# A change to a kernel

A Trainium2 kernel in raw Bass. Each change is traced through the code before it is run; then its result is given, and at the end why.

## The inputs

From the reference program:

~~~python
D_MODEL = 1024
BATCH = 1
SEQ = 512
DEPTH = 1
CHUNK = 64
Q_BLOCK = 128
EPS = 1e-6
GLA_HEADS = 4
GLA_DK = D_MODEL // 2 // GLA_HEADS
GLA_DV = D_MODEL // GLA_HEADS
GLA_GATE_RANK = 16
GLA_GATE_TEMP = 16.0
DSA_HEADS = 8
DSA_HEAD_DIM = 128
IDX_HEADS = 8
IDX_DIM = 64
TOPK_MAX = 256
N_GROUPS = 4
EXPERTS_PER_GROUP = 8
N_EXPERTS = N_GROUPS * EXPERTS_PER_GROUP
TOP_K_EXPERTS = 2
EXPERT_HIDDEN = D_MODEL // 2
GLA_QK_W = GLA_HEADS * GLA_DK
GLA_V_W = GLA_HEADS * GLA_DV
DSA_W = DSA_HEADS * DSA_HEAD_DIM
IN_SPLITS = (GLA_QK_W, GLA_QK_W, GLA_V_W, GLA_GATE_RANK, GLA_V_W,
             DSA_W, DSA_W, DSA_W, IDX_HEADS * IDX_DIM, IDX_DIM, IDX_HEADS,
             D_MODEL, D_MODEL)
IN_WIDTH = sum(IN_SPLITS)
kernel_name = "hybrid_gla_dsa_hiermoe_block"
_drawn_inputs = setup_inputs
def setup_inputs(seed: int = 0) -> dict:
    key = jax.random.key(seed)
    ks = jax.random.split(key, 24)
    f32 = jnp.float32
    L, D, F = DEPTH, D_MODEL, EXPERT_HIDDEN
    def nrm(k, shape, scale):
        return jax.random.normal(k, shape, f32) * scale
    return {
        "x": nrm(ks[0], (BATCH, SEQ, D), 1.0),
        "norm1_g": 1.0 + nrm(ks[1], (L, D), 0.05),
        "w_in": nrm(ks[2], (L, D, IN_WIDTH), D ** -0.5),
        "gla_w_a2": nrm(ks[3], (L, GLA_GATE_RANK, GLA_QK_W), GLA_GATE_RANK ** -0.5),
        "gla_b_a": nrm(ks[4], (L, GLA_QK_W), 0.02),
        "gla_norm_g": 1.0 + nrm(ks[5], (L, GLA_DV), 0.05),
        "dsa_q_norm_g": 1.0 + nrm(ks[6], (L, DSA_HEAD_DIM), 0.05),
        "dsa_k_norm_g": 1.0 + nrm(ks[7], (L, DSA_HEAD_DIM), 0.05),
        "idx_k_ln_g": 1.0 + nrm(ks[8], (L, IDX_DIM), 0.05),
        "idx_k_ln_b": nrm(ks[9], (L, IDX_DIM), 0.02),
        "w_branch_gla": nrm(ks[10], (L, GLA_V_W, D), GLA_V_W ** -0.5),
        "w_branch_dsa": nrm(ks[11], (L, DSA_W, D), DSA_W ** -0.5),
        "w_out": nrm(ks[12], (L, D, D), D ** -0.5),
        "norm2_g": 1.0 + nrm(ks[13], (L, D), 0.05),
        "w_router_group": nrm(ks[14], (L, D, N_GROUPS), D ** -0.5),
        "b_router_group": nrm(ks[15], (L, N_GROUPS), 0.01),
        "w_router_expert": nrm(ks[16], (L, D, N_EXPERTS), D ** -0.5),
        "b_router_expert": nrm(ks[17], (L, N_EXPERTS), 0.01),
        "w_exp_gate": nrm(ks[18], (L, N_EXPERTS, D, F), D ** -0.5),
        "w_exp_up": nrm(ks[19], (L, N_EXPERTS, D, F), D ** -0.5),
        "w_exp_down": nrm(ks[20], (L, N_EXPERTS, F, D), F ** -0.5),
    }
def setup_inputs(seed=0):
    import zlib
    import numpy as np
    out = dict(_drawn_inputs(seed))
    spreads = {}
    factors = {'gla_b_a': 5.175,
     'dsa_q_norm_g': 3.841,
     'dsa_k_norm_g': 3.947,
     'idx_k_ln_b': 3.817,
     'b_router_group': 31.508,
     'b_router_expert': 5.509}
    for name, (base, spread) in spreads.items():
        noise = np.random.default_rng([zlib.crc32(name.encode()), seed]).standard_normal(out[name].shape)
        drawn = base * np.exp(spread * noise) if base else spread * noise
        out[name] = __import__('jax').numpy.asarray(drawn.astype(out[name].dtype))
    for name, factor in factors.items():
        out[name] = (out[name] * factor).astype(out[name].dtype)
    return out
~~~

## The kernel

This version passes the check below. Parts that the changes do not touch are left out, as marked.

~~~python
from contextlib import ExitStack
import numpy as np
import concourse.bass as bass
from concourse import mybir
ALU = mybir.AluOpType
ACT = mybir.ActivationFunctionType
F32 = mybir.dt.float32
F32R = mybir.dt.float32r
BF16 = mybir.dt.bfloat16
I32 = mybir.dt.int32
U32 = mybir.dt.uint32
AX = mybir.AxisListType.X
# ... lines 13 to 22 left out
PIECE = 4096
class Steps:
# ... lines 25 to 30 left out
    def settle(self, n=None):
        self.eng.wait_ge(self.sem, self.base + (self.n if n is None else n))
def encoder_block(nc, x, norm1_g, w_in, gla_w_a2, gla_b_a, gla_norm_g, dsa_q_norm_g, dsa_k_norm_g,
# ... lines 34 to 45 left out
    NE = w_router_expert.shape[2]
# ... lines 47 to 50 left out
    T = S // P
    K = D // P
# ... lines 53 to 73 left out
    wgd = w_exp_gate[0].rearrange("e (p k) f -> e p k f", k=K)
    wud = w_exp_up[0].rearrange("e (p k) f -> e p k f", k=K)
    wgd_first, wud_first = [w[0, 0:2].rearrange("e (k p) f -> e p k f", k=K) for w in (w_exp_gate, w_exp_up)]
    wdd = w_exp_down[0].rearrange("e (h p c) d -> e p h c d", h=2, c=2)
    with ExitStack() as ctx:
# ... lines 79 to 122 left out
        AT, BT = [piece(i).rearrange("p (k t) -> p k t", k=K) for i in (9, 10)]
        AT_lo, BT_lo = [piece_r(i).rearrange("p (k t) -> p k t", k=K) for i in (9, 10)]
        AT_hi, BT_hi = [piece_r(i).rearrange("p (k t) -> p k t", k=K) for i in (3, 4)]
# ... lines 126 to 160 left out
        R = len(ring)
        w_place = [piece(i).rearrange("p (k f) -> p k f", k=K) for i in ring]
# ... lines 163 to 166 left out
        def both_of(e):
            i, j = ring[2 * e % R], ring[(2 * e + 1) % R]
            a, b = min(i, j), max(i, j)
            both = arena[:, a * PIECE:(b + 1) * PIECE].rearrange("p (q w) -> p q w", w=PIECE)[:, ::(b - a), :]
            return both.rearrange("p q (k f) -> p q k f", k=K), int(i > j)
# ... lines 172 to 189 left out
        before = sb("before", [P, P], BF16)
# ... lines 191 to 250 left out
        names = """setup_done g1_loaded wsm_loaded small_loaded ms_ready xn_ready xT_ready hT_hi_ready hT_lo_ready
            wsm_hi_ready wsm_lo_ready whi_ready wlo_ready AT_hi_ready AT_lo_ready BT_hi_ready BT_lo_ready
# ... lines 253 to 260 left out
            gu_part y_ready y_hi_ready y_lo_ready pick_ready comb_ps x_added
# ... lines 262 to 268 left out
        w_loaded = [sem(f"w_loaded{i}") for i in range(8)]
        wgu_loaded = [sem(f"wgu_loaded{i}") for i in range(R)]
# ... lines 271 to 274 left out
        N_IQ, N_GQ, N_GK, N_GV, N_GR, N_Q, N_DV, N_SA, N_END = [
            4 * b for b in (B_IQ, B_GQ, B_GK, B_GV, B_GR, B_Q, B_DV, B_SA, B_END)]
        Q_P = N_END
        Q_END = Q_P + 2 * K
        def pair_places(pair):
            b, second = divmod(pair, 2)
            if b in (B_GK, B_GV + 1, B_GR + 1):
                return 2 * 3 + second, 2 * 4 + second
            if b == B_DV:
                return 2 * 10 + 1 - second, 2 * 8 + 1 - second
            if pair == 2 * B_SA:
                return 2 * 5 + 1, 2 * 8
            return 2 * 1 + second, 2 * 2 + second
# ... lines 288 to 296 left out
        def loaded_at(q):
            if q < Q_P:
                return q % 8, q // 8 + 1
            return 4 + q % 4, Q_P // 8 + (q - Q_P) // 4 + 1
        loads_behind, user = [], {}
        for q in range(Q_END):
            place = (pair_places(q // 2)[0], q % 2)
            loads_behind.append(freed_by(user[place]) if place in user else 0)
            user[place] = q
        split_behind = list(loads_behind)
        split_behind[N_DV:N_DV + 4] = [N_DV - 2, N_DV - 2, N_DV - 1, N_DV - 1]
        split_behind[N_SA:N_SA + 2] = [N_DV + 4, N_DV + 4]
        LATER = tuple(range(1, T))
        ADMITTED = slice(P, S)
        def split_through(n):
            upto = n
            while upto < min(n + 4, Q_END - 1) and split_behind[upto + 1] <= n:
                upto += 1
            return upto
        SETUP_EPS, SETUP_WSM, SETUP_IDENT, SETUP_ALL, SETUP_TOKENS = 1, 2, 3, 4, 5
        KI_MEAN, KI_CEN, KI_SQ, KI_VAR = 1, 2, 3, 4
        TILES = 2 * T
        COMB_BANKS = (2, 3, 6)
        COPIED = {3: 0, TILES - 1: 4}
        ADDED = [j for j in range(TILES) if j not in COPIED]
        def last_added(j):
            return TILES * (PAIRS_E - 1) + ADDED.index(j) + 1
        LOTS_FROM = 24
# ... lines 325 to 330 stand in the diff
            p, q = divmod(e, 2)
            if p == 0:
# ... lines 333 to 339 stand in the diff
        assert NE % 3 == 2 and NE % 2 == 0
        UNITS = H * T
        SMALL_DMAS = 9
        def first_rows_T(k):
            return bank[2 + k % 6][:, k // 6 * P:(k // 6 + 1) * P]
        def index_units(n):
            u = 4 * (n - N_GQ - 1)
            return range(max(u, 0), min(max(u + 4, 0), (T - 1) * IH))
        GATE_PASSES = 3 * 2 * K
        early = [2] + [1] * UNITS + [0]
        late = [1] + [1 if u % 5 in (1, 3) else 0 for u in range(1, UNITS + 2)]
        first_pass = [0]
        for u in range(UNITS + 2):
            first_pass.append(min(first_pass[-1] + early[u] + late[u], GATE_PASSES))
        assert first_pass[-1] == GATE_PASSES
        def gate_tiles(u):
            return [p // 3 for p in range(first_pass[u], first_pass[u + 1]) if p % 3 == 2]
        block = ctx.enter_context(nc.Block())
        @block.sync
        def _(sp):
            def load_quarter(q, src):
                sp.dma_start(quarter(w_raw, q), src).then_inc(w_loaded[loaded_at(q)[0]], 16)
            for t in LATER:
                sp.dma_start(x_sb[:, t, :], xd[:, t, :]).then_inc(x_loaded[t], 16)
            sp.dma_start(x_sb[:, 0, :], xd[:, 0, :]).then_inc(x_loaded[0], 16)
            load_quarter(0, wind[:, :, O_IQ:O_IQ + P])
            with nc.allow_non_contiguous_dma(reason="a few narrow columns, once"):
                sp.dma_start(g1c[:, :], norm1_g[0].rearrange("(k p) -> p k", p=P)).then_inc(s["g1_loaded"], 16)
            load_quarter(1, wind[:, :, O_IQ + P:O_IQ + 2 * P])
# ... lines 369 to 373 left out
            for q in range(2, 4):
                load_quarter(q, wind[:, :, O_IQ + q * P:O_IQ + (q + 1) * P])
# ... lines 376 to 388 left out
            def load_next(q):
# ... lines 390 to 396 left out
                load_quarter(q, wind[:, :, at:at + P])
# ... lines 398 to 403 left out
            for f in range(2):
                for i, src in enumerate((pad_, pbd_)):
                    sp.wait_ge(s["acc_ready"], freed_by(Q_P + 2 * f + i - 4))
                    load_quarter(Q_P + 2 * f + i, src[:, :, f * P:(f + 1) * P])
            sp.wait_ge(s["acc_ready"], N_END)
            for hf in range(2):
                sp.dma_start(wout_sb[hf], woutd[:, :, hf * BLK:(hf + 1) * BLK]).then_inc(s["wout_loaded"], 16)
            with sp.Fori(0, K // 2 - 1) as g:
                for j in range(2):
                    sp.wait_ge(s["f_ready"], g * 2 + (j + 1))
                    for i, src in enumerate((pad_, pbd_)):
                        load_quarter(Q_P + 2 * j + i, src[:, :, bass.ds(g * (2 * P) + (j + 2) * P, P)])
            def load_down(e):
                sp.dma_start(wdn[e % 3], wdd[e]).then_inc(wdn_loaded[e % 3], 16)
            def load_down_half(e, h, c=slice(0, 2)):
                sp.dma_start(wdn_half(e, h)[:, c, :], wdd[e][:, h, c, :]).then_inc(wdn_loaded[e % 3], 16)
            for e in range(2):
                load_down_half(e, 0)
                load_down_half(e + 3, 1)
            sp.wait_ge(s["f_ready"], K)
            def expert(dram, e):
                return dram[bass.ds(e, 1)].rearrange("e p k f -> p (e k) f")
            def expert_down(e):
                return wdd[bass.ds(e, 1)].rearrange("e p h c d -> p (e h) c d")
            sp.dma_start(x2, xd).then_inc(s["x_again"], 16)
            CHUNKS = slice(0, K), slice(0, K // 2), slice(K // 2, K)
            def load(u, ks=CHUNKS[0]):
                if u // 2 < 2:
                    src = wud_first if u % 2 else wgd_first
# ... lines 433 to 441 stand in the diff
            sp.wait_ge(wout_lo_ready[0], K)
            sp.wait_ge(s["low_mix_used"], 1)
            load(2)
            sp.wait_ge(s["x_out_ready"], T)
            load(3)
            sp.wait_ge(s["low_mix_used"], 2)
            load(4)
            sp.wait_ge(s["x_out_ready"], T + 2)
            load_down_half(2, 0)
            sp.wait_ge(s["x_out_ready"], T + 3)
            load_down_half(2, 1, slice(0, 1))
            sp.wait_ge(s["x_out_ready"], 2 * T)
            load(5)
            load_down_half(2, 1, slice(1, 2))
            load(6)
            sp.wait_ge(s["lg_ps"], T)
            load_down_half(1, 1)
            sp.wait_ge(s["xg_T"], 1)
            sp.wait_ge(s["idx_ps"], 1)
            load_down_half(0, 1)
            for i in range(3):
                sp.wait_ge(s["gu_part"], i + 1)
                load(R, slice(2 * i, 2 * i + 2))
                load(R + 1, slice(2 * i, 2 * i + 2))
            sp.wait_ge(s["gu_ready"], 1)
            load(R, slice(6, K))
            load(R + 1, slice(6, K))
            sp.wait_ge(s["gu_part"], 4)
            load(R + 2, CHUNKS[1])
            load(R + 3, CHUNKS[1])
            sp.wait_ge(s["gu_ready"], 2)
            load(R + 2, CHUNKS[2])
            load(R + 3, CHUNKS[2])
            for e in range(4, NE - 1):
                if e > 4:
                    sp.wait_ge(s["gu_ready"], e - 2)
                    if e < LOTS_FROM:
                        load(2 * e + 1)
# ... lines 480 to 487 stand in the diff
                if e < NE - 2:
                    sp.wait_ge(s["y_ready"], e - 2)
                    if e == 4:
# ... lines 491 to 502 stand in the diff
                sp.wait_ge(s["y_ready"], NE)
                with sp.Fori(0, n_more) as t:
                    e = sp.value_load(own_i[0:1, bass.ds(t, 1)], min_val=0, max_val=NE - 1)
                    sp.wait_ge(s["y_ready"], t + NE)
                    sp.dma_start(w_place[0], expert(wgd, e)).then_inc(s["m_w"], 16)
                    sp.dma_start(w_place[1], expert(wud, e)).then_inc(s["m_w"], 16)
                    sp.dma_start(wdn[0], expert_down(e))\
                        .then_inc(s["m_w"], 16)
            for j in ADDED:
                hf, t = divmod(j, T)
                sp.wait_ge(s["x_added"], last_added(j))
                sp.dma_start(outd[:, t, hf * BLK:(hf + 1) * BLK], x2[:, t, hf * BLK:(hf + 1) * BLK])\
                    .then_inc(s["out_stored"], 16)
            sp.wait_ge(s["out_stored"], 16 * TILES)
        @block.tensor
        def _(pe):
            mm, tr = nc.tensor.matmul, nc.tensor.transpose
            def begin(n):
                if n >= 2:
                    pe.wait_ge(acc_free[n % 2], n // 2)
            def feature_pass(n, i):
                if i == 0:
                    begin(n)
                    pe.wait_ge(s["whi_ready"], n + 1)
                if i == 2:
                    pe.wait_ge(s["wlo_ready"], n + 1)
                w, h = quarter(w_lo if i == 2 else w_hi, n), hT_lo if i == 1 else hT_hi
                cols = ADMITTED if n < N_GQ else slice(0, S)
# ... lines 531 to 538 left out
            def token_tile(n):
# ... lines 540 to 543 left out
                for h, w in ((hT_hi, hi), (hT_lo, hi), (hT_hi, lo)):
                    if w is lo:
                        pe.wait_ge(s["wlo_ready"], 4 * b + 4)
                    for k in range(K):
                        last = mm(bank[n % 2][:, :], h[:, k, t * P:(t + 1) * P], w[:, :, k, :],
                                  start=(w is hi and h is hT_hi and k == 0), stop=(w is lo and k == K - 1))
# ... lines 550 to 558 left out
            def first_tile(w, h, k):
                return mm(bank[0][:, ADMITTED], quarter(w, 0)[:, k, :], h[:, k, ADMITTED],
                          start=(w is w_hi and h is hT_hi and k == 0), stop=(w is w_lo and k == K - 1))
# ... lines 562 to 583 left out
            for w, h in ((wsm_hi, hT_hi), (wsm_lo, hT_hi), (wsm_hi, hT_lo)):
                for k in range(K):
                    last = mm(bank[6][0:SMALL, :], w[:, k, :], h[:, k, :],
                              start=(w is wsm_hi and h is hT_hi and k == 0), stop=(h is hT_lo and k == K - 1))
# ... lines 588 to 603 left out
            def index_logits(u):
                i, h = u // IH + 1, u % IH
                n, half = (i + 1) * P, slice(h % 2 * ID, h % 2 * ID + ID)
# ... lines 607 to 651 left out
            def pair_kv(t, two):
# ... lines 653 to 659 left out
                for h in (2 * two, 2 * two + 1):
                    for c in range(2):
                        rows = slice(c * CHUNK, (c + 1) * CHUNK)
# ... lines 663 to 666 left out
            def pair_out(t):
# ... lines 668 to 670 left out
                for h in range(GH):
                    for c in range(2):
                        rows = slice(c * CHUNK, (c + 1) * CHUNK)
# ... lines 674 to 736 left out
            def branch_pass(f, i, part):
                src_hi, src_lo, which = ((AT_hi, AT_lo, "AT"), (BT_hi, BT_lo, "BT"))[i]
                q = Q_P + 2 * f + i
                place = Q_P + 2 * (f % 2) + i
# ... lines 741 to 814 left out
            PASSES = (HIGH, LOW_MIX, LOW_W), (LOW_MIX, LOW_W, HIGH)
            def out_pass(n, i, ks):
                hf, t = divmod(n, T)
                m, w = ((mix_hi, wout_hi[hf]), (mix_lo, wout_hi[hf]), (mix_hi, wout_lo[hf]))[i]
                first, last_one = i == PASSES[hf][0], i == PASSES[hf][-1]
                if n >= 4 and first:
# ... lines 821 to 823 left out
                for k in ks:
                    if t == 0 and first:
# ... lines 826 to 830 left out
                    last = mm(bank[4 + n % 4][:, :], m[:, k, t, :], w[:, k, :],
                              start=(first and k == 0), stop=(last_one and k == K - 1))
# ... lines 833 to 857 left out
            def first_rows(t, ks=range(K)):
# ... lines 859 to 862 left out
                if t == 0:
                    pe.wait_ge(s["x2_ready"], 2 * T if K - 1 in ks else T + 1)
                for k in ks:
# ... lines 866 to 873 left out
            router_logits(T - 1, 1)
            ranks(T - 2)
            first_rows(0, range(4, K))
            first_rows(1)
            first_rows(T - 2, range(4))
            ranks(T - 1)
            first_rows(T - 2, range(4, K))
            for j in range(T):
                last = mm(bank[3][:, 0:NE], ones_b[:, :], mask_b[:, j, :],
                          start=(j == 0), stop=(j == T - 1))
            last.then_inc(s["counts_ready"], 1)
            first_rows(T - 1)
            pe.wait_ge(s["placed"], T)
            for t in range(T):
                tokens_of_slots(t)
            def slot_scales():
                pe.wait_ge(s["rsg_ready"], 1)
                for t in range(T):
                    for k in range(TOP_E):
                        for half in range(2):
                            last = mm(bank[2][half * WIDE:(half + 1) * WIDE, 0:2 * NE], in_slot[:, t, k, :],
                                      rsg[:, k, t].rearrange("p v e -> p (v e)"),
                                      start=(t == 0 and k == 0), stop=(t == T - 1 and k == TOP_E - 1))
                last.then_inc(s["slot_sc_ps"], 1)
            def gather_transposes(b, done, ks=range(K)):
                for k in ks:
                    last = tr(bank[4 + k // 4 * 3][:, k % 4 * P:(k % 4 + 1) * P],
# ... lines 901 to 912 stand in the diff
                last.then_inc(done, 1)
            def hidden_transposes(done):
                for c in range(2):
                    last = tr(bank[5][:, c * P:(c + 1) * P], hid.rearrange("p (q c) -> p c q", c=2)[:, c, :], ident[:, :])
                last.then_inc(done, 1)
            def down(onto, halves, q, done):
                for k in range(F // P):
                    for hf in range(2):
                        half = (hf + q) % 2
                        last = mm(onto[half * WIDE:(half + 1) * WIDE, :], hidT[:, k % 2, k // 2, :],
                                  halves[k // 2][:, k % 2, hf * 512:(hf + 1) * 512], start=(k == 0), stop=(k == F // P - 1))
                last.then_inc(done, 1)
            def combine_tile(onto, picked, hi, lo, t, done):
                mm(onto, picked[:, t * P:(t + 1) * P], hi, start=True, stop=False)
                mm(onto, picked[:, t * P:(t + 1) * P], lo, start=False, stop=True).then_inc(done, 1)
            def combine(tiles):
                for c in tiles:
                    p, j = divmod(c, TILES)
                    hf, t = divmod(j, T)
                    if t == 0:
                        pe.wait_ge(s["pick_ready"], 2 * p + hf + 1)
                        pe.wait_ge(s["y_lo_ready"], 4 * p + 4 if hf else 4 * p + 3)
                    if c >= 3:
                        pe.wait_ge(s["x_added"], c - 2)
                    combine_tile(bank[COMB_BANKS[c % 3]][:, :], pick[hf], y_hi[p % 2][hf], y_lo[p % 2][hf], t, s["comb_ps"])
            def combine_last():
                p = PAIRS_E - 1
                pe.wait_ge(s["x_added"], TILES * p)
                for j, b in COPIED.items():
                    hf, t = divmod(j, T)
                    mm(bank[b][:, :], ident[:, :], x2[:, t, hf * BLK:(hf + 1) * BLK], start=True, stop=False)
                for j in range(TILES):
                    hf, t = divmod(j, T)
                    if t == 0:
                        pe.wait_ge(s["pick_ready"], 2 * p + hf + 1)
                        pe.wait_ge(s["y_lo_ready"], 4 * p + 4 if hf else 4 * p + 3)
                    b = COPIED[j] if j in COPIED else COMB_BANKS[ADDED.index(j) % 3]
                    if j not in COPIED and ADDED.index(j) >= 3:
                        pe.wait_ge(s["x_added"], last_added(ADDED[ADDED.index(j) - 3]))
                    cols = slice(t * P, (t + 1) * P)
                    mm(bank[b][:, :], pick[hf][:, cols], y_hi[p % 2][hf], start=j not in COPIED, stop=False)
                    mm(bank[b][:, :], pick[hf][:, cols], y_lo[p % 2][hf], start=False, stop=True)\
                        .then_inc(s["comb_ps"], 1)
            def product(e):
                gate, up = 2 * e, 2 * e + 1
                up_loaded = wgu_loaded[up % R], wgu_loads(up)
                pe.wait_ge(wgu_loaded[gate % R], wgu_loads(gate))
                if e < LOTS_FROM:
# ... lines 961 to 967 stand in the diff
                gather_transposes(p % 2, s["xg_T"], ks)
            def transposes_of(e):
                pe.wait_ge(s["hid_ready"], e + 1)
                hidden_transposes(s["hidT_ps"])
            def down_of(e):
                pe.wait_ge(s["hidT_ready"], e + 1)
                pe.wait_ge(wdn_loaded[e % 3], wdn_loads(e))
                if e >= 1 and y_bank(e) is bank[1]:
                    pe.wait_ge(s["y_lo_ready"], 2 * e)
                down(y_bank(e), [wdn_half(e, h) for h in range(2)], e % 2, s["y_ready"])
            product(0)
            slot_scales()
            product(1)
            for e in range(2):
                transposes_of(e)
                next_rows(1, range(e * K // 2, (e + 1) * K // 2))
# ... lines 984 to 996 stand in the diff
                combine(third)
            n_more = pe.value_load(own_i[0:1, MORE:MORE + 1], min_val=0, max_val=MORE)
            with pe.If(n_more > 0):
                pe.wait_ge(s["x_added"], TILES * (PAIRS_E - 1))
                pe.wait_ge(s["y_lo_ready"], 2 * NE)
                with pe.Fori(0, n_more) as t:
                    pe.wait_ge(s["m_xg"], t * 16 + 16)
                    gather_transposes(0, s["xg_T"])
                    pe.wait_ge(s["m_w"], t * 48 + 48)
                    pe.wait_ge(s["he_ready"], t + (NE + 1))
                    gate_up(bank[0], both_of(0)[0], 0, s["gu_ready"])
                    pe.wait_ge(s["hid_ready"], t + (NE + 1))
                    hidden_transposes(s["hidT_ps"])
                    pe.wait_ge(s["hidT_ready"], t + (NE + 1))
                    down(bank[1], [wdn[0][:, h] for h in range(2)], 0, s["y_ready"])
                    pe.wait_ge(s["y_lo_ready"], t * 2 + (2 * NE + 2))
                    pe.wait_ge(s["m_pick"], t * 2 + 2)
                    for j in range(TILES):
                        hf, i = divmod(j, T)
                        if j >= 3:
                            pe.wait_ge(s["m_added"], t * TILES + (j - 2))
                        combine_tile(bank[COMB_BANKS[j % 3]][:, :], m_pick[hf], y_hi[0][hf], y_lo[0][hf], i, s["m_comb"])
                    pe.wait_ge(s["m_added"], t * TILES + TILES)
            combine_last()
        @block.scalar
        def _(act):
# ... lines 1023 to 1035 left out
            done = [1]
            def split_hi(upto):
                while done[0] <= min(upto, Q_END - 1):
                    q = done[0]
                    act.wait_ge(w_loaded[loaded_at(q)[0]], 16 * loaded_at(q)[1])
# ... lines 1041 to 1043 left out
                    done[0] += 1
# ... lines 1045 to 1074 left out
            def evict_tokens(n, first, dst, func=ACT.Copy):
                half, t = divmod(n - first, T)
# ... lines 1077 to 1119 left out
            def evict_out(t, hf):
                act.wait_ge(s["oT_ready"], 2 * t + hf + 1)
                A(AT[:, 4 * hf:4 * hf + 4, t * P:(t + 1) * P],
# ... lines 1123 to 1149 left out
                evict_tokens(n, N_DV, dv)
                if n == N_DV:
                    root(2 * H - 1)
                if n in (N_DV + 1, N_DV + 2):
                    evict_out(T - 1, n - N_DV - 1)
            def gate_tile(n):
                before_tile(N_SA + n)
                act.wait_ge(s["acc_ready"], N_SA + n + 1)
                A(gates[n // K][:, n % K], by_token_tile(bank[n % 2][:, :]), ACT.Exp, scale=-1.0)\
                    .then_inc(acc_free[n % 2], 1)
            def hi_of(dst, src, k, done_):
                A(dst[:, k], src[:, k], ACT.Copy).then_inc(s[done_], 1)
            act.wait_ge(s["AT_ready"], 2 * T)
            for u in range(UNITS + 2):
                if u < UNITS:
                    n = (u % T + 1) * P
                    act.wait_ge(s["lmax_ready"], u + 1)
                    A(prob[u % 3][:, 0:n], prob[u % 3][:, 0:n], ACT.Exp, bias=nmx[:, u:u + 1],
                      scale=float(HD) ** -0.5, accum_out=psm[:, u:u + 1]).then_inc(s["prob_ready"], 1)
                if u >= 2:
                    v = u - 2
                    n = (v % T + 1) * P
                    act.wait_ge(s["pT_ready"], v + 1)
                    if v >= 3:
                        act.wait_ge(s["av_done"], v - 2)
                    A(probT[v % 3][:, 0:n], bank[4 + v % 2][:, 0:n], ACT.Copy).then_inc(s["pT_evicted"], 1)
                    if v % T == 0 and v >= T:
# ... lines 1177 to 1186 stand in the diff
            act.wait_ge(s["av_done"], UNITS)
            A(BT[:, H - 1, :], bank[6 + (H - 1) % 2][:, :], ACT.Copy).then_inc(s["BT_ready"], 1)
            act.wait_ge(s["BT_ready"], H)
            hi_of(BT_hi, BT, H - 1, "BT_hi_ready")
            split_hi(Q_P + 3)
            for f in range(K):
                split_hi(Q_P + 2 * f + 5)
                if f >= 1:
                    act.wait_ge(s["mix_ready"], f)
                    hi_of(mix_hi, mixT, f - 1, "mix_hi_ready")
            act.wait_ge(s["AT_used"], 1)
            for hf in range(2):
                act.wait_ge(s["wout_loaded"], 16 * (hf + 1))
                for k in range(K):
                    hi_of(wout_hi[hf], wout_sb[hf], k, "wout_hi_ready")
                if hf == 0:
                    act.wait_ge(s["f_ready"], K)
                    act.wait_ge(s["mix_ready"], K)
                    hi_of(mix_hi, mixT, K - 1, "mix_hi_ready")
            rows = x2_rows.rearrange("(t p) d -> p t d", p=P)
            def mean_square_of_x2(t, hf):
                act.wait_ge(s["x2_ready"], T * hf + t + 1)
                if t or hf:
                    act.wait_ge(s["h2_ms"], T * hf + t + hf)
                A(squares, x2[:, t, hf * BLK:(hf + 1) * BLK], ACT.Square, scale=float(D) ** -0.5,
                  accum_out=(ms if hf else ms_first)[:, t:t + 1]).then_inc(s["h2_ms"], 1)
            def root_of_x2(t):
# ... lines 1214 to 1216 left out
                act.wait_ge(s["x2T_ps"], T * hf + t + 1)
                A(x2T[:, 4 * hf:4 * hf + 4, t * P:(t + 1) * P],
                  bank[hf][:, :].rearrange("p (k t) -> p k t", k=4), ACT.Copy).then_inc(s["x2T_ready"], 1)
            for t in range(T):
                mean_square_of_x2(t, 0)
            act.wait_ge(s["h2_ms"], T)
            A(ms_first[:, :], ms_first[:, :], ACT.Identity, bias=eps[:, 0:1]).then_inc(s["h2_ms"], 1)
            act.dma_start(rows[:, :, 0:BLK], x2[:, :, 0:BLK]).then_inc(s["x2_stored"], 16)
            for t in range(T):
                evict_x2T(t, 0)
            for t in range(T):
                act.wait_ge(s["x2_ready"], T + t + 1)
                evict_x2T(t, 1)
                act.dma_start(rows[:, t, BLK:D], x2[:, t, BLK:D]).then_inc(s["x2_stored"], 16)
                mean_square_of_x2(t, 1)
                root_of_x2(t)
            act.wait_ge(s["exps_in"], 1)
            A(tg[:, :, :], tg[:, :, :], ACT.Exp).then_inc(s["exps_out"], 1)
            A(wt[:, 1, :], wt[:, 1, :], ACT.Exp).then_inc(s["exps_out"], 1)
            def high_parts(onto, b, q, done):
                for hf in range(2):
                    half = (hf + q) % 2
                    rows = slice(half * WIDE, (half + 1) * WIDE)
                    A(y_hi[b][hf][rows, :], onto[rows, :], ACT.Copy).then_inc(done, 1)
            act.wait_ge(s["slot_sc_ready"], 1)
            def silu(e):
                act.wait_ge(s["gu_ready"], e + 1)
# ... lines 1244 to 1255 stand in the diff
                    act.wait_ge(s["comb_ps"], TILES * (p - 1))
                high_parts(y_bank(e), p % 2, q, s["y_hi_ready"])
            n_more = act.value_load(own_i[0:1, MORE:MORE + 1], min_val=0, max_val=MORE)
            with act.If(n_more > 0):
                act.wait_ge(s["comb_ps"], TILES * (PAIRS_E - 1))
                with act.Fori(0, n_more) as t:
                    act.wait_ge(s["m_xg"], t * 16 + 16)
                    A(m_scratch[0:WIDE, :], xg[0][0:WIDE, :], ACT.Square, scale=float(D) ** -0.5,
                      accum_out=m_ms[0:WIDE, :]).then_inc(s["m_sq"], 1)
                    act.wait_ge(s["m_sq"], t + 1)
                    A(m_ms[0:WIDE, :], m_ms[0:WIDE, :], ACT.Sqrt, bias=eps[0:WIDE, 0:1]).then_inc(s["m_root"], 1)
                    act.wait_ge(s["gu_ready"], t + (NE + 1))
                    act.wait_ge(s["m_rs"], t * 3 + 3)
                    A(silu_g, gate_half(0), ACT.Silu, scale=m_sc[:, 0:1]).then_inc(s["silu_ready"], 1)
                    act.wait_ge(s["hidT_ps"], t + (NE + 1))
                    A(hidT, bank[5][:, 0:HALF].rearrange("p (c h s) -> p c h s", c=2, h=2), ACT.Copy)\
                        .then_inc(s["hidT_ready"], 1)
                    act.wait_ge(s["y_ready"], t + (NE + 1))
                    high_parts(bank[1], 0, 0, s["y_hi_ready"])
            for i, (j, b) in enumerate(COPIED.items()):
                hf, t = divmod(j, T)
                act.wait_ge(s["comb_ps"], TILES * (PAIRS_E - 1) + j + 1)
                A(x2[:, t, hf * BLK:(hf + 1) * BLK], bank[b][:, :], ACT.Copy).then_inc(s["act_s"], 1)
                act.wait_ge(s["act_s"], 2 * T + i + 1)
                act.dma_start(outd[:, t, hf * BLK:(hf + 1) * BLK], x2[:, t, hf * BLK:(hf + 1) * BLK])\
                    .then_inc(s["out_stored"], 16)
            act.wait_ge(s["out_stored"], 16 * TILES)
        @block.vector
        def _(dve):
# ... lines 1285 to 1305 left out
            for k in range(K):
                lo_of_rows(K, k, slice(0, P), first_rows_T(k))
# ... lines 1308 to 1558 left out
            def evict_gathered(q, done, g2=g2w):
# ... lines 1560 to 1564 left out
                last.then_inc(done, 1)
# ... lines 1566 to 1646 left out
            st.settle()
            st.did(V.tensor_scalar(tabf[:, :, :], tabf[:, :, :], float(ROWS), None, ALU.add))
            st.settle()
            V.tensor_copy(tab_more[:, :, :], tabf[:, :, :]).then_inc(s["own_ready"], 1)
            dve.wait_ge(s["slot_sc_ps"], 1)
            V.tensor_copy(slot_sc[:, :, :], bank[2][:, 0:2 * NE].rearrange("p (v e) -> p v e", v=2))\
                .then_inc(s["slot_sc_ready"], 1)
            dve.wait_ge(s["slot_sc_ready"], 1)
            dve.wait_ge(s["setup_done"], SETUP_TOKENS)
            def add_tile(j, picture):
                hf, t = divmod(j, T)
                return V.tensor_tensor(x2[:, t, hf * BLK:(hf + 1) * BLK], picture,
                                       x2[:, t, hf * BLK:(hf + 1) * BLK], ALU.add)
            def add_combined(tiles):
                for c in tiles:
                    dve.wait_ge(s["comb_ps"], c + 1)
                    if c >= TILES:
                        dve.wait_ge(s["x_added"], c - TILES + 1)
                    add_tile(c % TILES, bank[COMB_BANKS[c % 3]][:, :]).then_inc(s["x_added"], 1)
            def pick_tokens(p):
                for hf in range(2):
                    V.tensor_scalar(pick[hf], tok_iota, tok_pair[:, hf, p:p + 1], None, ALU.is_equal)\
                        .then_inc(s["pick_ready"], 1)
            def low_part(onto, b, q, hf, done):
                half = (hf + q) % 2
                rows = slice(half * WIDE, (half + 1) * WIDE)
                V.tensor_tensor(y_lo[b][hf][rows, :], onto[rows, :], y_hi[b][hf][rows, :].bitcast(F32), ALU.subtract)\
# ... lines 1674 to 1680 stand in the diff
            def low_parts(e):
                for hf in range(2):
                    dve.wait_ge(s["y_hi_ready"], 2 * e + hf + 1)
                    low_part(y_bank(e), e // 2 % 2, e % 2, hf, s["y_lo_ready"])
            gated(0)
            gated(1)
            low_parts(0)
            dve.wait_ge(s["xg_T"], 2)
            for q in range(2):
                evict_gathered(q, s["he_ready"])
            low_parts(1)
            pick_tokens(0)
            for e in range(2, NE - 2):
                p, q = divmod(e, 2)
                gated(e)
                if p + 1 < PAIRS_E:
                    dve.wait_ge(s["xg_T"], p + 2)
                    evict_gathered(q, s["he_ready"])
                first, second, third = combined_in(e)
                add_combined(first + second + third)
# ... lines 1701 to 1714 stand in the diff
            with dve.If(n_more > 0):
                dve.wait_ge(s["x_added"], TILES * (PAIRS_E - 1))
                with dve.Fori(0, n_more) as t:
                    dve.wait_ge(s["xg_T"], t + (PAIRS_E + 1))
                    evict_gathered(0, s["he_ready"])
                    V.tensor_copy(tok_more[0:WIDE, 0:1], row_more[0:WIDE, 0:1])
                    V.tensor_copy(tok_more[WIDE:P, 1:2], row_more[WIDE:P, 0:1]).then_inc(s["m_rs"], 1)
                    dve.wait_ge(s["m_root"], t + 1)
                    V.reciprocal(m_sc[0:WIDE, 0:1], m_ms[0:WIDE, :])
                    V.reciprocal(m_sc[WIDE:P, 0:1], m_ms[0:WIDE, :]).then_inc(s["m_rs"], 1)
                    dve.wait_ge(s["m_rs"], t * 3 + 2)
                    V.tensor_tensor(m_sc[:, 1:2], m_sc[:, 0:1], row_more[:, 1:2].bitcast(F32), ALU.mult)\
                        .then_inc(s["m_rs"], 1)
                    for hf in range(2):
                        V.tensor_scalar(m_pick[hf], tok_iota, tok_more[:, hf:hf + 1], None, ALU.is_equal)\
                            .then_inc(s["m_pick"], 1)
                    dve.wait_ge(s["m_rs"], t * 3 + 3)
                    dve.wait_ge(s["silu_ready"], t + (NE + 1))
                    V.scalar_tensor_tensor(hid, up_half(0), m_sc[:, 1:2], silu_g,
                                           ALU.mult, ALU.mult).then_inc(s["hid_ready"], 1)
                    for hf in range(2):
                        dve.wait_ge(s["y_hi_ready"], t * 2 + (2 * NE + hf + 1))
                        low_part(bank[1], 0, 0, hf, s["y_lo_ready"])
                    for j in range(TILES):
                        dve.wait_ge(s["m_comb"], t * TILES + (j + 1))
                        add_tile(j, bank[COMB_BANKS[j % 3]][:, :]).then_inc(s["m_added"], 1)
# ... lines 1741 to 1746 left out
        def _(pool):
# ... lines 1748 to 1778 left out
            def split_lo(first, end):
                for q in range(first, end):
# ... lines 1781 to 1783 left out
            pool.wait_ge(w_loaded[0], 16)
# ... lines 1785 to 1837 left out
            def head_lo(which, k):
                src, lo, hi = (AT, AT_lo, AT_hi) if which == "AT" else (BT, BT_lo, BT_hi)
# ... lines 1840 to 1843 left out
            for u in range(UNITS + 2):
# ... lines 1845 to 1847 left out
                if u >= T and u % T == 0:
                    head_lo("AT", u // T - 1)
# ... lines 1850 to 1852 left out
            split_lo(split, Q_P + 4)
            split_lo(Q_P + 4, Q_END)
# ... lines 1855 to 1860 left out
            def scatter(entries, k, t, end, done):
                pool.indirect_dma_start(
                    out=row_token, out_offset=bass.IndirectOffsetOnAxis(ap=entries[:, k, t:t + 1], axis=0),
                    in_=entry[:, k, t, :], in_offset=None, bounds_check=end - 1, oob_is_err=False)\
                    .then_inc(done, 16)
# ... lines 1866 to 1877 left out
            def gather(sl, tokens, done):
                pool.indirect_dma_start(
                    out=xg[sl], out_offset=None, in_=x2_rows,
                    in_offset=bass.IndirectOffsetOnAxis(ap=tokens, axis=0),
                    bounds_check=S - 1, oob_is_err=False).then_inc(done, 16)
# ... lines 1883 to 1927 left out
~~~

## The check

Each version is built for the chip and then run in the instruction-level simulator with its race detector on. The run must end, and the outputs must be finite and agree with the reference within bounds. A version can fail by a data race, a semaphore race, a deadlock, NaN or inf, wrong values, a read of memory that it has not written, or a refusal by the build. The simulator fills memory that was never written with NaN and refuses most reads of bytes that still belong to an earlier tile.

## Change 1, to the kernel above

~~~diff
--- before.py
+++ after.py
@@ -325,6 +325,12 @@
         LOTS = {R: 4, R + 1: 4, R + 2: 2, R + 3: 2, **{u: 2 for u in range(2 * LOTS_FROM, 2 * NE)}}
         def wgu_loads(u):
             return 16 * sum(LOTS.get(v, 1) for v in range(u % R, u + 1, R))
+        def second_quarter_loaded(e):
+            return w_loaded[e % 3]
+        def fourth_quarter_loaded(e):
+            return w_loaded[4 + e % 3]
+        def quarter_loads(e, projections):
+            return 16 * projections + 32 * ((e - LOTS_FROM) // 3 + 1)
         def wdn_loads(e):
             return 16 * (e // 3 + 3)
         def combined_in(e):
@@ -333,7 +339,7 @@
                 return [], [], []
             tiles = list(range(TILES * (p - 1), TILES * p))
             if p == PAIRS_E - 1:
-                return ([], tiles[6:], []) if q else (tiles[:3], tiles[3:4], tiles[4:6])
+                return (tiles[5:7], tiles[7:], []) if q else (tiles[:3], tiles[3:4], tiles[4:5])
             tiles = tiles[T * q:T * q + T]
             first = 2 if q else 0
             return tiles[:first], tiles[first:first + 1], tiles[first + 1:]
@@ -433,9 +439,15 @@
                 else:
                     src = wud if u % 2 else wgd
                 sp.dma_start(w_place[u % R][:, ks, :], src[u // 2][:, ks, :]).then_inc(wgu_loaded[u % R], 16)
-            def load_both(e, ks, u):
-                sp.dma_start(w_place[2 * e % R][:, ks, :], wgd[e][:, ks, :]).then_inc(wgu_loaded[u % R], 16)
-                sp.dma_start(w_place[(2 * e + 1) % R][:, ks, :], wud[e][:, ks, :]).then_inc(wgu_loaded[u % R], 16)
+            def load_quarter(e, i, landed):
+                ks = slice(2 * i, 2 * i + 2)
+                sp.dma_start(w_place[2 * e % R][:, ks, :], wgd[e][:, ks, :]).then_inc(landed, 16)
+                sp.dma_start(w_place[(2 * e + 1) % R][:, ks, :], wud[e][:, ks, :]).then_inc(landed, 16)
+            def load_quarters(e):
+                load_quarter(e, 0, wgu_loaded[2 * e % R])
+                load_quarter(e, 1, second_quarter_loaded(e))
+                load_quarter(e, 2, wgu_loaded[(2 * e + 1) % R])
+                load_quarter(e, 3, fourth_quarter_loaded(e))
             sp.wait_ge(s["mix_ready"], K)
             load(0)
             load(1)
@@ -480,8 +492,7 @@
                     if e + 1 < LOTS_FROM:
                         load(2 * e + 2)
                     if e >= LOTS_FROM:
-                        load_both(e, CHUNKS[1], 2 * e)
-                        load_both(e, CHUNKS[2], 2 * e + 1)
+                        load_quarters(e)
                 if e == 4:
                     sp.wait_ge(s["y_ready"], 1)
                     load_down_half(3, 0)
@@ -491,12 +502,12 @@
                         load_down_half(4, 0)
                     else:
                         load_down(e)
+            sp.wait_ge(s["y_ready"], NE - 4)
+            load_down(NE - 2)
             sp.wait_ge(s["gu_ready"], NE - 3)
-            load_both(NE - 1, CHUNKS[1], 2 * NE - 2)
-            load_both(NE - 1, CHUNKS[2], 2 * NE - 1)
-            for e in (NE - 2, NE - 1):
-                sp.wait_ge(s["y_ready"], e - 2)
-                load_down(e)
+            load_quarters(NE - 1)
+            sp.wait_ge(s["y_ready"], NE - 3)
+            load_down(NE - 1)
             sp.wait_ge(s["own_ready"], 1)
             n_more = sp.value_load(own_i[0:1, MORE:MORE + 1], min_val=0, max_val=MORE)
             with sp.If(n_more > 0):
@@ -901,12 +912,12 @@
                               xg[b].rearrange("p (q k) -> p k q", k=K)[:, k, :], ident[:, :])
                 if K - 1 in ks:
                     last.then_inc(done, 1)
-            def gate_up(onto, both, q, done, parts=(), second_lot=None):
+            def gate_up(onto, both, q, done, parts=(), quarters=None):
                 for k in range(K):
                     if k in parts:
                         last.then_inc(s["gu_part"], 1)
-                    if k == K // 2 and second_lot is not None:
-                        pe.wait_ge(*second_lot)
+                    if quarters is not None and k in (2, 4, 6):
+                        pe.wait_ge(*quarters[k // 2 - 1])
                     for hf in range(2):
                         last = mm(onto[hf * WIDE:(hf + 1) * WIDE, :], hTe[q][:, k, :],
                                   both[:, :, k, hf * HALF:(hf + 1) * HALF], start=(k == 0), stop=(k == K - 1))
@@ -961,7 +972,8 @@
                     pe.wait_ge(*up_loaded)
                 pe.wait_ge(s["he_ready"], e + 1)
                 gate_up(product_bank(e), both_of(e)[0], e % 2, s["gu_ready"], {0: (2, 4, 6), 1: (4,)}.get(e, ()),
-                        up_loaded if e >= LOTS_FROM else None)
+                        ((second_quarter_loaded(e), quarter_loads(e, Q_P // 8)), up_loaded,
+                         (fourth_quarter_loaded(e), quarter_loads(e, Q_P // 8 + (Q_END - Q_P) // 4))) if e >= LOTS_FROM else None)
             def next_rows(p, ks=range(K)):
                 pe.wait_ge(s["he_ready"], 2 * p)
                 pe.wait_ge(xg_loaded[p % 2], 16 * ((p + 1) // 2))
@@ -984,13 +996,10 @@
                 down_of(e)
             for e in range(2, NE):
                 first, second, third = combined_in(e)
-                if e < NE - 1:
-                    product(e)
+                product(e)
                 if e % 2 == 0 and e < NE - 2:
                     next_rows(e // 2 + 1)
                 combine(first)
-                if e == NE - 2:
-                    product(NE - 1)
                 transposes_of(e)
                 combine(second)
                 down_of(e)
@@ -1177,10 +1186,10 @@
                         act.wait_ge(s["av_done"], v)
                         h = v // T - 1
                         A(BT[:, h, :], bank[6 + h % 2][:, :], ACT.Copy).then_inc(s["BT_ready"], 1)
+                if u >= T and u % T == 0:
+                    hi_of(AT_hi, AT, u // T - 1, "AT_hi_ready")
                 for n in gate_tiles(u):
                     gate_tile(n)
-                if u >= T and u % T == 0:
-                    hi_of(AT_hi, AT, u // T - 1, "AT_hi_ready")
                 if u > T and u % T == 2 and u // T - 1 < H - 1:
                     act.wait_ge(s["BT_ready"], u // T)
                     hi_of(BT_hi, BT, u // T - 1, "BT_hi_ready")
@@ -1244,12 +1253,12 @@
                 A(silu_g, gate_half(e), ACT.Silu, scale=slot_sc[:, 0, e:e + 1]).then_inc(s["silu_ready"], 1)
             for e in range(NE):
                 p, q = divmod(e, 2)
-                if e not in (1, NE - 1):
+                if e != 1:
                     silu(e)
                 act.wait_ge(s["hidT_ps"], e + 1)
                 A(hidT, bank[5][:, 0:HALF].rearrange("p (c h s) -> p c h s", c=2, h=2), ACT.Copy)\
                     .then_inc(s["hidT_ready"], 1)
-                if e in (0, NE - 2):
+                if e == 0:
                     silu(e + 1)
                 act.wait_ge(s["y_ready"], e + 1)
                 if p >= 2:
@@ -1674,7 +1683,7 @@
                     .then_inc(done, 1)
             def gated(e):
                 dve.wait_ge(s["silu_ready"], e + 1)
-                if e in (1, NE - 1):
+                if e == 1:
                     dve.wait_ge(s["hidT_ps"], e)
                 V.scalar_tensor_tensor(hid, up_half(e), slot_sc[:, 1, e:e + 1], silu_g,
                                        ALU.mult, ALU.mult).then_inc(s["hid_ready"], 1)
@@ -1701,14 +1710,12 @@
                 if q == 1:
                     pick_tokens(p)
                 low_parts(e)
-            first, second, third = combined_in(NE - 2)
-            gated(NE - 2)
-            add_combined(first)
-            gated(NE - 1)
-            add_combined(second + third)
-            low_parts(NE - 2)
-            first, second, third = combined_in(NE - 1)
-            add_combined(first + second + third)
+            for e in (NE - 2, NE - 1):
+                first, second, third = combined_in(e)
+                gated(e)
+                add_combined(first + second + third)
+                if e == NE - 2:
+                    low_parts(e)
             pick_tokens(PAIRS_E - 1)
             low_parts(NE - 1)
             n_more = dve.value_load(own_i[0:1, MORE:MORE + 1], min_val=0, max_val=MORE)
~~~

### Trace

1. Hunks in order.
 - Helpers: `second_quarter_loaded(e)` is `w_loaded[e % 3]`, `fourth_quarter_loaded(e)` is `w_loaded[4 + e % 3]`, and `quarter_loads` gives wait values.
 - `combined_in`: tail tiles are regrouped 3,1,1 and 2,1.
 - SP: `load_both` becomes `load_quarter(e, i, landed)` and `load_quarters`, eight DMAs per expert from expert 24.
 - SP tail: `load_down(NE - 2)`, `load_quarters(NE - 1)` and `load_down(NE - 1)` are reordered.
 - PE: `gate_up` waits at k = 2, 4, 6; `product` passes three pairs; `product(NE - 1)` moves into its own trip.
 - ACT: `hi_of(AT_hi, ...)` moves ahead of `gate_tile`; the special silu case of NE-1 goes.
 - DVE: `gated(NE - 1)` loses its hidT wait, and the tail becomes a loop.

2. Does redefining `load_quarter` in the SP function break earlier calls? The old two-argument calls all run before the new `def` executes: quarters 0 to 3, `load_next`, and the Q_P loops stand above it. After it only `load_quarters` calls the name, with three arguments. No old call is visible below.

3. Tail tile coverage. With NE = 32 and T = 4, TILES = 8 and PAIRS_E is 16 by its uses. For e = 30: tiles 0-2, 3, 4 of pair 14. For e = 31: 5-6, 7. All eight occur once, in order, for both PE and DVE since both call `combined_in`. `combine_last` still waits `TILES * p`.

4. Is `hid` overwritten too early now that `gated(31)` drops `dve.wait_ge(s["hidT_ps"], e)`? `gated(31)` waits silu_ready 32. ACT issues silu(31) after `act.wait_ge(s["hidT_ps"], 31)` in trip 30, so the transposes of `hid` have completed. The same wait covers `silu_g`, since hidT_ps 31 follows hid_ready 31, which is the end of gated(30). The removed wait is implied.

5. Does the tail form a cycle? PE trip 30 runs product(30), combine 0-2, transposes_of(30), tile 3, down_of(30), tile 4, then product(31). DVE runs gated(30), adds tiles 0-4, then low_parts(30), which needs ACT's high parts, which need y_ready 31 from down_of(30). PE's tile 4 needs x_added only through tile 1 of the pair. Then product(31), silu(31), gated(31) follow. Every wait points to something issued earlier on the other queue.

6. Down-weight slots: `load_down(30)` writes wdn[0], last read by expert 27; y_ready 28 is NE-4. `load_down(31)` writes wdn[1], last read by expert 28; y_ready 29 is NE-3. Both agree with `sp.wait_ge`. For gate and up, R = 6 fits the load sequence, so expert 31 takes expert 28's places and gu_ready 29 is the right wait.

7. The moved AT_hi copy: it writes pieces 3 and 4, with `AT_ready` 2T already waited before the loop. The printed `pair_places` sends gate weights of the SA blocks to pieces 1, 2, 5 and 8, not to 3 or 4. The copy no longer queues behind a gate tile, which cannot add a cycle since it waits on nothing itself. The Pool side of head_lo is left out.

8. Now the new counts. First the fourth quarter: w_loaded[4..6]. How many projection loads does each semaphore get before expert 24? `loaded_at(q)` gives q % 8 for q < Q_P and 4 + q % 4 after. Q_P = N_END = 4 * B_END. The printed widths in blocks of 512 give IQ 1, GQ 1, GK 1, GV 2, GR 2, Q and K 4, DV 2, and the two gates 4, in the order of the N_ list. The sum is 17. The SA size agrees with `GATE_PASSES = 3 * 2 * K`, 16 tiles of 128, four blocks; the B_ definitions themselves are left out.

9. So Q_P = 68. Quarters 0 to 63 give every semaphore 8 loads. Quarters 64 to 67 go to w_loaded[0..3], making 9 there. Quarters 68 to 83 go to w_loaded[4..7], four each: 12. The formula for q = 68, `4 + q % 4` with count `Q_P // 8 + 0 + 1` = 9, is the natural continuation of this, which supports the odd block count. ACT's `split_hi` also waits q = 64 on w_loaded[0] at 16 × 9 = 144.
 The fourth quarter's argument is 8 + 4 = 12, hence 192 + 32 = 224 for expert 24, exactly both DMAs. That one closes.

10. The second quarter's argument is `Q_P // 8` = 8. For e = 24, w_loaded[0] starts at 144. `quarter_loads(24, 8)` is 128 + 32 × (0 // 3 + 1) = 160. The two DMAs of quarter 1, gate and up, take it 144 to 176. The wait at 160 needs only 16 of the 32 units. For e = 27: base 176, wait 192, full 208. For e = 30: base 208, wait 224, full 240. Experts 25 and 28 on w_loaded[1], and 26, 29, 31 on [2] and [1], have the same deficit of 16.

11. Does something else order the second DMA? At k = 2 the only earlier waits of product(24) are on wgu_loaded[gate], which counts quarter 0, and he_ready. The wait on up_loaded, quarter 2, comes at k = 4, after k = 2 and 3 have read `both[:, :, k, ...]`, gate and up alike. Both quarter-1 DMAs are issued back to back on SP with no wait between. The Trainium skill's page on DMA states that completion is not FIFO per issuing engine, and that two DMAs in flight on one semaphore can fill a count together. So 160 can be met by the gate DMA, by the up DMA, or by a mix of their engine increments, while quarter 1 of either is unlanded.

12. Consequence: the wait at 160 is ambiguous, and the matmuls at k = 2 and 3 read weights whose write nothing orders before them. The first is a property of the wait, met before the matmul; the second is a data race on the arena.

13. Weighing. The remaining tail, slots and tile counts hold up. The second-quarter count is one load short, because 68 is not a multiple of 8 and w_loaded[0..3] carry nine loads. It holds on every schedule from expert 24. The forecast is a semaphore race at that wait, with the data race on the same bytes as its near rival; the only doubt over the count is the unprinted B_ constants.

Verdict before the run: it fails with a semaphore race (chance of passing: 7 in 100).

### Result

The version failed with a semaphore race.

~~~text
SemaphoreRace: PE (I-5186) waits for semaphore $233 w_loaded0 >= 160, which can be met by SP (I-400) (incremented it to 160) and also by SP (I-401) (incremented it to 176): on hardware the wait may pass after either.
~~~

## Trying a fix

Steps 9 and 10 already found this. The message's 160 is `quarter_loads(24, 8)`. `w_loaded0` stands at 144, I-400 (gate) takes it to 160 and I-401 (up) to 176. The repair must pass 9 projection loads for the second quarter; the fourth's 12 is right.

~~~diff
--- before.py
+++ after.py
@@ -973,5 +973,5 @@
                 pe.wait_ge(s["he_ready"], e + 1)
                 gate_up(product_bank(e), both_of(e)[0], e % 2, s["gu_ready"], {0: (2, 4, 6), 1: (4,)}.get(e, ()),
-                        ((second_quarter_loaded(e), quarter_loads(e, Q_P // 8)), up_loaded,
+                        ((second_quarter_loaded(e), quarter_loads(e, Q_P // 8 + 1)), up_loaded,
                          (fourth_quarter_loaded(e), quarter_loads(e, Q_P // 8 + (Q_END - Q_P) // 4))) if e >= LOTS_FROM else None)
             def next_rows(p, ks=range(K)):
~~~

Experts 24, 27 and 30 now wait for 176, 208 and 240, each the full count; `w_loaded[1]` and `w_loaded[2]` follow the same sums. The next loads on a semaphore are issued only behind `gu_ready` of the expert three earlier, so behind its wait, and no wait exceeds its supply. What remains is a second fault hidden by the first, in the reordered tail or the moved AT_hi copy; both traced sound, with some lines unprinted. Chance of passing: 90 in 100.

The patched version passed the check.

The run confirms that the count was the fault and that no second one stands behind it in the simulator; the patched version was not run on a chip. The patch cures: the wait before k = 2 now needs both DMAs of the quarter, an order the matmuls require. It gives up no part of the change. The same 9 is what `loaded_at(Q_P - 1)[1]` returns, so the call in `product` could pass that instead of `Q_P // 8 + 1`. The moved AT_hi copy and the reordered tail passed with it, but no run tested either alone.

## Why change 1 failed

The message gives the rule: a wait that either of two DMAs can meet does not show that both have landed. Before the change `load_both` signalled only `wgu_loaded`, whose every load `wgu_loads` counts through `LOTS`. A chip would be harmed too (not run): by the Trainium skill's DMA page two DMAs in flight can fill one count together, so the matmuls at k = 2 and 3 could read weights that have not landed.

The trace in hindsight. The forecast was right and for the right cause. Step 10 decided it, and its later figures for experts 27 and 30 recount correctly.

Step 6 is false in "R = 6 fits the load sequence". The whole loads run through `load(6)`, then `load(R)` to `load(R + 3)` follow, and expert 5 begins with `load(2 * e + 1)`, which is 11; so R is 7. Expert 31 then takes places 6 and 0, last used by experts 27 and 28, not expert 28's two places. The wait gu_ready 29 still suffices. Step 7 is false in saying that the AT_hi copy writes pieces 3 and 4: `AT_hi, BT_hi` are built from `(3, 4)` in that order, so AT_hi is piece 3 alone and piece 4 is BT_hi; its conclusion does not depend on this.

The data race of steps 11 and 12 is the same fault, absent from the patched version. Steps 8 and 9 leaned on the unprinted B_ constants; the message's numbers confirm the nine loads on `w_loaded[0]`.

To carry over. When loads are moved onto a semaphore that earlier loads already used, count those earlier loads for each index separately, remainder included, and check that the wait equals the total once all the DMAs whose data the reader needs are counted.
